# A change to a kernel

A Trainium2 kernel in raw Bass. Each change is traced through the code before it is run; then its result is given, and at the end why.

## The inputs

From the reference program:

~~~python
D_MODEL = 1024
BATCH = 1
SEQ = 256
DEPTH = 2
N_A_LAYERS = DEPTH // 2
N_B_LAYERS = DEPTH - N_A_LAYERS
PLE_DIM = 256
D_FF = 2816
EPS = 1e-6
N_SUBNORMS = 8
MLSTM_HEADS = 4
MLSTM_DV = D_MODEL // MLSTM_HEADS
MLSTM_DK = MLSTM_DV // 2
MLSTM_CHUNK = 128
MLSTM_QK_W = MLSTM_HEADS * MLSTM_DK
MLSTM_IN = 2 * MLSTM_QK_W + 2 * D_MODEL + 2 * MLSTM_HEADS
DIFF_HEAD_DIM = 64
DIFF_HEADS = D_MODEL // (2 * DIFF_HEAD_DIM)
Q_BLOCK = 128
DEPTH_2 = 1
D_CONV = D_MODEL
CONV_WIDTH = 3
N_HEADS = 16
HEAD_DIM = 64
D_ATTN = N_HEADS * HEAD_DIM
ATTN_PATTERNS = ((128, 1), (512, 4), (2048, 16))
QB = 128
IN_COLS = 4 * D_CONV + 4 * D_ATTN + 2 * D_MODEL
_drawn_inputs = setup_inputs
def setup_inputs(seed=0):
    out = dict(first_inputs(seed))
    for name, value in second_inputs(seed + 1).items():
        if name != "x":
            out[name + "_2"] = value
    return out
def setup_inputs(seed=0):
    import zlib
    import numpy as np
    out = dict(_drawn_inputs(seed))
    spreads = {}
    factors = {'norm_g_2': 8.0, 'b_merge_2': 42.401, 'final_g_2': 7.35, 'w_out_attn_2': 3.569}
    for name, (base, spread) in spreads.items():
        noise = np.random.default_rng([zlib.crc32(name.encode()), seed]).standard_normal(out[name].shape)
        drawn = base * np.exp(spread * noise) if base else spread * noise
        out[name] = jnp.asarray(drawn.astype(out[name].dtype))
    for name, factor in factors.items():
        out[name] = (out[name] * factor).astype(out[name].dtype)
    return out
~~~

## The kernel

This version passes the check below. Parts that the changes do not touch are left out, as marked.

~~~python
import math
from contextlib import ExitStack
import numpy as np
import concourse.bass as bass
from concourse import mybir
F32 = mybir.dt.float32
F32R = mybir.dt.float32r
BF16 = mybir.dt.bfloat16
I32 = mybir.dt.int32
ALU = mybir.AluOpType
ACT = mybir.ActivationFunctionType
AX = mybir.AxisListType.X
P = 128
TILES = 2
D = 1024
KT = D // P
# ... lines 17 to 27 left out
MH, MDK, MDV = 4, 128, 256
DH = 8
# ... lines 30 to 33 left out
_N = dict(F0=FFN_SLOTS, MI=12, MO=4, F1=FFN_SLOTS, P0=5, KV=8, F2=FFN_SLOTS, DQ=4, DO=4,
# ... lines 35 to 41 left out
T = {k: i for i, k in enumerate(("F0", "MI", "MO", "F1", "P0", "KV", "F2", "DQ", "DO", "F3", "P1",
                                 "HI", "HC", "HA", "HO"))}
PRE = dict(F0=0, MI=1, F1=2, P0=3, KV=4, F2=4, DQ=5, F3=6, P1=7, HI=8)
POST = dict(F0=0, MO=1, F1=2, P0=3, F2=4, DO=5, F3=6, P1=7)
FINAL_SUM = 17
FFN_NO = dict(F0=0, F1=1, F2=2, F3=3)
GAIN = dict(F0=0, MI=16, F1=32, P0=48, F2=64, DQ=80, F3=96, P1=112, KV=128, HI=136)
CONVW = 144
H_ORDER = [8, 9, 10, 11, 12, 13, 0, 4, 1, 5, 6, 2, 7, 3, 14, 15, 16, 17, 18, 19]
# ... lines 51 to 56 stand in the diff
class At:
    def __init__(self, s, turn=None):
        self.s, self.turn = s, turn
        self.raw, self.spl = s % NRAW, s % NSPL
    def plus(self, n):
        return At(self.s + n, self.turn)
    def count(self, n=0):
        return self.s + 1 + n if self.turn is None else self.turn * NSPL + (self.s + 1 + n)
    def raw_count(self):
        base = 32 * (self.s // NRAW + 1)
        return base if self.turn is None else self.turn * (32 * NSPL // NRAW) + base
def psum_units(u):
    return u + 1 - (4 if u >= 4 * T["HC"] else 0)
def program(nc, A, out):
    ctx = ExitStack()
    with ctx:
        def sb(name, shape, dt=F32):
            return ctx.enter_context(nc.sbuf_tensor(name, shape, dt))
        def sem(name):
            return ctx.enter_context(nc.semaphore(name))
# ... lines 77 to 85 left out
        x = sb("x_res", [P, TILES, D])
        scaled = sb("scaled", [P, 2, 512])
        squares = sb("squares", [P, D], BF16)
        ident = sb("ident", [P, P])
# ... lines 90 to 115 left out
        gain_bc = area(0, D)
# ... lines 117 to 119 left out
        gate_sb = area(3072, TILES, D)
        hb = area(5120, TILES, D)
        p_nat = area(5120, TILES, 256)
        kT = area(11776, 8, 256)
        v_sh = area(9728, TILES, D)
        kn = area(3072, TILES, D)
        qn = area(2048, TILES, D)
# ... lines 127 to 132 left out
        subln = area(9500, P)
        dstat = area(9632, 2, 16)
        hstat = area(9664, 64)
# ... lines 136 to 139 left out
        m_v = area(6144, TILES, D)
        m_sig = area(8192, TILES, D)
        m_h = area(10240, TILES, D)
        m_am = area(12288, TILES, 512)
        m_PT = (area(3584, 512), area(13312, 512))
        m_C = area(2048, D)
# ... lines 146 to 148 left out
        (m_e, m_l, m_lf, m_b, m_a, m_mx, m_negmx, m_last, m_lrow, m_exp0, m_exp1, m_den, m_rden, m_hssq, m_hmean,
# ... lines 150 to 155 left out
        h_s = area(6144, 2, TILES, 512)
# ... lines 157 to 177 left out
        acc = ctx.enter_context(nc.psum_tensor("acc", [P, TILES, D], F32))
        gu = ctx.enter_context(nc.psum_tensor("gu", [P, TILES, 512], F32))
        tb = ctx.enter_context(nc.psum_tensor("tb", [P, 2, 512], F32))
# ... lines 181 to 223 left out
        def tok(t):
            return slice(t * P, (t + 1) * P)
# ... lines 226 to 256 left out
        m_num_in_psum = sem("m_num_in_psum")
        m_h_ready = sem("m_h_ready")
# ... lines 259 to 273 left out
        d_o_ready = sem("d_o_ready")
        d_y_ready = sem("d_y_ready")
        h_evac = sem("h_evac")
        h_pl_in_psum = sem("h_pl_in_psum")
        h_pl_ready = sem("h_pl_ready")
# ... lines 279 to 288 left out
        h_z_ready = sem("h_z_ready")
# ... lines 290 to 297 left out
        def _(sp):
            def small_loads():
# ... lines 300 to 307 left out
                sp.dma_start(bg_bc[:], A["mlstm_b_gates"].broadcast_to([P, 8])).then_inc(wg_landed, 16)
# ... lines 309 to 379 left out
        def _(pool):
            pool.memset(ident[:], 0.0).then_inc(consts_ready, 1)
# ... lines 382 to 413 left out
        def _(act):
            linked = [0]
            def link(ins):
                linked[0] += 1
                ins.then_inc(act_link, 1)
                act.wait_ge(act_link, linked[0])
# ... lines 420 to 513 left out
            def p_hi(layer):
                act.wait_ge(pt_in_psum, layer + 1)
                nc.scalar.copy(pT_hi[:], (acc[:, 1, 0:512], tb[:, 1, :])[layer].rearrange("p (k c) -> p k c", k=2)
                               ).then_inc(pt_hi_ready, 1)
            def ple(name, layer, following):
                m, s0 = PRE[name], S[name]
                ahead(At(s0 + 1))
                def gate(t):
                    act.wait_ge(rstd_ready, 2 * m + t + 1)
                    for c in range(2):
                        act.wait_ge((tile0_used, slot_used)[t], s0 + 1 + 2 * c + 2)
                        nc.scalar.activation(gate_sb[:, t, 512 * c:512 * c + 512], (gu, tb)[c][:, t, :],
# ... lines 526 to 542 left out
            def mlstm():
# ... lines 544 to 566 left out
                for w in range(4):
                    act.wait_ge(m_pl_in_psum, w + 1)
                    dst = (m_qT, m_kT)[w // 2][:, :, tok(w % 2)]
                    nc.scalar.copy(dst, tb[:, w % 2, :].rearrange("p (h c) -> p h c", h=MH)
# ... lines 571 to 581 left out
                def turned_p(t):
                    act.wait_ge(m_pt_in_psum, t + 1)
                    nc.scalar.copy(m_PT[t], tb[:, t, :]).then_inc(m_pt_ready, 1)
                def head_sums(t):
                    act.wait_ge(m_h_ready, t + 1)
                    for h in range(MH):
                        ins = nc.scalar.activation(squares[:, MDV * h:MDV * h + MDV],
                                                   m_h[:, t, MDV * h:MDV * h + MDV], ACT.Square,
                                                   accum_out=m_hssq[:, 4 * t + h:4 * t + h + 1])
                    ins.then_inc(m_hsums, 1)
                    act.wait_ge(m_hsums, t + 1)
                output_gate(4, 0)
# ... lines 594 to 601 stand in the diff
                t_hi("MO", 0)
                t_hi("MO", 1)
                load_gain(A["norm_g"][0, 3])
                out_linear("MO", "F1")
            def diff():
# ... lines 607 to 611 left out
                for w in range(4):
# ... lines 613 to 615 left out
                    nc.scalar.copy(qT[:, 4 * (w % 2):4 * (w % 2) + 4, tok(w // 2)],
                                   tb[:, w % 2, :].rearrange("p (k c) -> p k c", k=4)).then_inc(d_pl_ready, 1)
                for step in range(DH + 3):
                    h = step
                    if h < DH:
# ... lines 621 to 629 left out
                    if 0 <= h < DH:
# ... lines 631 to 633 left out
                        nc.scalar.copy(difT[:, h % 2, :], acc[:, 0, 512 * (h % 2):512 * (h % 2) + LCOLS]
                                       ).then_inc(d_dt_ready, 1)
                    h = step - 3
                    if 0 <= h < DH:
                        act.wait_ge(d_o_in_psum, h + 1)
                        src = acc[:, 1, 512 * (h % 2):512 * (h % 2) + 2 * P].rearrange("p (t c) -> p t c", t=2)
                        nc.scalar.copy(qn[:, :, tok(h)], src)
                        if h:
                            act.wait_ge(d_o_ready, h)
                        for t in range(TILES):
                            ins = nc.scalar.activation(squares[:, tok(t)], src[:, t, :], ACT.Square,
                                                       accum_out=hstat[:, DH * t + h:DH * t + h + 1])
                        ins.then_inc(d_o_ready, 1)
                act.wait_ge(d_o_ready, DH)
                t_hi("DO", 0)
                t_hi("DO", 1)
                out_linear("DO", "F3")
            def hybrid():
# ... lines 652 to 655 left out
                def step(k):
# ... lines 657 to 666 left out
                    if 0 <= h < AH:
# ... lines 668 to 670 left out
                        nc.scalar.copy(h_pT[:, h % 2, :], tb[:, 0, 0:LCOLS]).then_inc(h_pt_ready, 1)
                def units(c):
                    dst = H_UNITS[c]
                    for t in range(TILES):
                        w = H_UNIT_NO[c] + t
                        act.wait_ge(h_pl_in_psum, w + 1)
                        nc.scalar.copy(dst[:, :, tok(t)], tb[:, 1, :].rearrange("p (k c) -> p k c", k=4)
                                       ).then_inc(h_pl_ready, 1)
                steps = 0
                for c in range(20):
                    for j in range(2):
                        if c + j and c < 18:
                            ahead(At(s0 + 2 * c + j))
                        if H_UNITS.get(H_UNITS_AT.get((c, j))) is not None:
                            units(H_UNITS_AT[c, j])
# ... lines 686 to 688 left out
                    if c in (10, 12, 14, 15):
                        for t in range(TILES):
                            act.wait_ge((tile0_used, slot_used)[t], s0 + 2 * c + 2)
                            act.wait_ge(h_pl_in_psum, H_S_FREE[c] + t)
                            nc.scalar.activation(h_s[:, H_PLACE[c], t, :], acc[:, t, 512 * (c % 2):512 * (c % 2) + 512],
                                                 ACT.Silu, scale=r(t)).then_inc(h_silu, 1)
                    if c == 15:
                        act.wait_ge(h_conv, 1)
                        act.dma_start(h_bm, A["b_merge_2"].broadcast_to([P, 2 * D])).then_inc(h_bm_landed, 16)
# ... lines 698 to 705 left out
                for t in range(TILES):
                    act.wait_ge((tile0_used, slot_used)[t], S["HC"])
                    act.wait_ge(h_z_ready, 4)
# ... lines 709 to 782 left out
            act.dma_start(subln, A["diff_subln"].broadcast_to([P, P])).then_inc(d_landed, 16)
# ... lines 784 to 792 left out
        def _(dve):
            linked = [0]
            def link(ins):
                linked[0] += 1
                ins.then_inc(dve_link, 1)
                dve.wait_ge(dve_link, linked[0])
# ... lines 799 to 816 left out
            def t_units(q, t):
                def scale(u):
                    dve.wait_ge(t_in_psum, psum_units(u))
                    if u >= 2:
                        dve.wait_ge(t_lo_ready, u - 1)
                    dst, src = scaled[:, u % 2, :], t_bank(q, t, u % 2)
                    if q in GAIN:
                        v.tensor_tensor(dst.rearrange("p (k c) -> p k c", k=4),
                                        src.rearrange("p (k c) -> p k c", k=4),
                                        gain_of(q, u % 2), ALU.mult).then_inc(t_scaled, 1)
                    else:
                        v.tensor_copy(dst, src).then_inc(t_scaled, 1)
                def low(u):
                    half = u % 2
                    dve.wait_ge(t_hi_ready, u + 1)
                    to = (slice(4 * half, 4 * half + 4), tok(t))
                    v.tensor_tensor(xT_lo[:, to[0], to[1]], scaled[:, u % 2, :].rearrange("p (k c) -> p k c", k=4),
                                    xT_hi[:, to[0], to[1]].bitcast(F32), ALU.subtract).then_inc(t_lo_ready, 1)
                u0 = 4 * T[q] + 2 * t
                scale(u0)
                scale(u0 + 1)
                low(u0)
                low(u0 + 1)
# ... lines 840 to 845 left out
            def boundary(name, gain_no, weight, src, last_slot, following, before=None, between=None):
                n = POST[name]
                dve.wait_ge(gain_landed, 16 * gain_no)
                for t in range(TILES):
# ... lines 850 to 855 left out
                    for half in range(2):
                        cols = slice(512 * half, 512 * half + 512)
# ... lines 858 to 863 left out
                        v.scalar_tensor_tensor(x[:, t, cols], ytmp[:, half, :], weight * ZS, x[:, t, cols],
                                               ALU.mult, ALU.add).then_inc(x_ready, 1)
# ... lines 866 to 907 left out
            def ple(name, layer, gain_no, following):
                def gated(t):
                    dve.wait_ge(gate_ready, 4 * layer + 2 * t + 2)
                    v.tensor_tensor(hb[:, t, :], acc[:, t, :], gate_sb[:, t, :], ALU.mult).then_inc(hb_ready, 1)
                    dve.wait_ge(hb_ready, 2 * layer + t + 1)
                boundary(name, gain_no, 1.0, hb, None, following, before=gated)
            def mlstm():
# ... lines 915 to 929 left out
                for t in range(TILES):
                    ins = v.scalar_tensor_tensor(m_g[:, t, :], tb[:, 1, 8 * t:8 * t + 8], r(t), bg_bc[:],
                                                 ALU.mult, ALU.add)
# ... lines 933 to 941 left out
                link(v.tensor_copy(m_b, tb[:, 1, 16:24]))
                link(v.tensor_tensor(m_a.rearrange("p (t h) -> p t h", t=2), li,
                                     m_b.rearrange("p (t h) -> p t h", t=2), ALU.subtract))
                def diag(t):
                    v.tensor_tensor(m_diag.rearrange("p (h c) -> p h c", h=MH),
                                    ident[:].unsqueeze(1).broadcast_to([P, MH, P]),
                                    m_a[:, 4 * t:4 * t + 4].unsqueeze(2).broadcast_to([P, MH, P]),
                                    ALU.mult).then_inc(m_diag_ready, 1)
                def causal_max(t):
                    dve.wait_ge(m_spread, t + 1)
                    link(v.tensor_tensor(m_am[:, t, :].rearrange("p (h c) -> p h c", h=MH),
                                         tb[:, 0, :].rearrange("p (h c) -> p h c", h=MH),
                                         causal[:, 0:P].unsqueeze(1).broadcast_to([P, MH, P]), ALU.add))
# ... lines 955 to 965 left out
                link(v.tensor_copy(m_lrow, tb[:, 1, 24:32]))
                link(v.tensor_tensor(m_prev, m_lrow[:, 0:4], m_lrow[:, 4:8], ALU.add))
# ... lines 968 to 975 left out
                v.tensor_tensor(m_ksc.rearrange("p (h c) -> p h c", h=MH),
                                m_kn[:, 0, :].rearrange("p (h c) -> p h c", h=MH),
                                m_exp0[:, 4:8].unsqueeze(2).broadcast_to([P, MH, P]), ALU.mult
                                ).then_inc(m_ksc_ready, 1)
                def heads(ap):
                    return ap.rearrange("p (h c) -> p h c", h=MH)
                def per_head(ap):
                    return ap.unsqueeze(2).broadcast_to([P, MH, MDV])
                def weigh(t):
                    dve.wait_ge(m_scores_in_psum, t + 1)
                    dve.wait_ge(m_w_ready, t + 1)
                    link(v.tensor_tensor(m_am[:, t, :], tb[:, t, :], m_am[:, t, :], ALU.mult))
                    v.tensor_reduce(m_den[:, 4 * t:4 * t + 4], heads(m_am[:, t, :]), AX, ALU.add
# ... lines 989 to 991 left out
                v.tensor_copy(m_n, acc[:, 1, 512:516]).then_inc(m_state_ready, 1)
                dve.wait_ge(m_inter_in_psum, 1)
                dve.wait_ge(m_exped, 2)
                v.tensor_tensor(m_qn_den, acc[:, 1, 516:520], m_exp1[:, 4:8], ALU.mult).then_inc(m_qn_den_ready, 1)
                dve.wait_ge(m_inter_in_psum, 2)
                link(v.tensor_tensor(heads(m_h[:, 1, :]), gu[:].rearrange("p a (b c) -> p (a b) c", b=2),
                                     per_head(m_exp1[:, 4:8]), ALU.mult))
                weigh(1)
                dve.wait_ge(m_p_ready, 2)
                link(v.tensor_tensor(m_den[:, 4:8], m_den[:, 4:8], m_qn_den, ALU.add))
                link(v.scalar_tensor_tensor(m_den, m_den, -1.0, m_den, ALU.mult, ALU.max))
                link(v.tensor_tensor(m_den[:, 0:4], m_den[:, 0:4], m_exp0[:, 0:4], ALU.max))
                link(v.tensor_tensor(m_den[:, 4:8], m_den[:, 4:8], m_exp1[:, 0:4], ALU.max))
                link(v.reciprocal(m_rden, m_den))
# ... lines 1006 to 1018 stand in the diff
                    c = slice(4 * t, 4 * t + 4)
                    rsqrt_steps(m_hssq[:, c], m_hmean[:, c], m_hz[:, c], nt_[:, 0:4], 1.0 / MDV)
                    link(v.tensor_scalar(m_hz[:, c], m_hz[:, c], ZS, None, ALU.mult))
                    for h in range(MH):
                        cols = slice(MDV * h, MDV * h + MDV)
                        ins = v.scalar_tensor_tensor(m_h[:, t, cols], m_h[:, t, cols],
                                                     m_hz[:, 4 * t + h:4 * t + h + 1], gain_bc[:, cols],
                                                     ALU.mult, ALU.mult)
# ... lines 1027 to 1032 stand in the diff
                m, s0 = PRE["DQ"], S["DQ"]
                dve.wait_ge(d_landed, 32)
                for a in range(2):
                    link(v.tensor_tensor(lamv[:, 128 * a:128 * a + 64], lamv[:, 128 * a:128 * a + 64],
                                         lamv[:, 128 * a + 64:128 * a + 128], ALU.mult))
                v.tensor_reduce(lamp[:, 0:2], lamv.rearrange("p (a d) -> p a d", a=2)[:, :, 0:64], AX, ALU.add
# ... lines 1039 to 1041 left out
                link(v.tensor_scalar(lamp[:, 5:6], lamp[:, 4:5], -LAM0, None, ALU.add))
                dve.wait_ge(rstd_ready, 2 * m + 2)
                for t in range(TILES):
                    dve.wait_ge((tile0_used, slot_used)[t], s0 + 4)
                    v.tensor_scalar(qn[:, t, :], acc[:, t, :], rstd[:, 2 * m + t:2 * m + t + 1], 0.125,
                                    ALU.mult, ALU.mult).then_inc(d_qn_ready, 1)
                for step in range(DH + 1):
                    h = step
                    if h < DH:
# ... lines 1051 to 1054 left out
                        for t in range(TILES):
                            for a in range(2):
                                cols = slice(P * t, P * t + P * (t + 1))
                                i = 4 + 2 * t + a
                                v.tensor_tensor_reduce(s[:, LCOLS * a + P * t:LCOLS * a + P * t + P * (t + 1)],
                                                       (tb, gu)[a][:, h % 2, cols], causal[:, cols], -1.0, 3.0e38,
                                                       ALU.add, ALU.min, st[:, i:i + 1]).then_inc(d_negmax, 1)
                    h = step - 1
                    if h >= 0:
# ... lines 1064 to 1070 left out
                        d = dif[:, h % 2, :]
                        v.tensor_scalar(d[:, 0:P], s[:, 0:P], st[:, 12:13], None, ALU.mult)
                        link(v.tensor_scalar(d[:, P:LCOLS], s[:, P:LCOLS], st[:, 14:15], None, ALU.mult))
                        v.scalar_tensor_tensor(d[:, 0:P], s[:, LCOLS:LCOLS + P], st[:, 13:14], d[:, 0:P],
# ... lines 1075 to 1091 stand in the diff
                dve.wait_ge(rstd_ready, 2 * m + 2)
                def r(t):
                    return rstd[:, 2 * m + t:2 * m + t + 1]
                def bank(c, t):
                    return acc[:, t, 512 * (c % 2):512 * (c % 2) + 512]
                def step(k):
                    h = k
                    if h < AH:
# ... lines 1100 to 1103 left out
                        link(v.scalar_tensor_tensor(s, rel[:], 2.0 ** (-8.0 * (h + 1) / AH), gu[:, h % 2, 0:LCOLS],
                                                    ALU.mult, ALU.add))
# ... lines 1106 to 1109 left out
                    if 0 <= h < AH:
                        dve.wait_ge(h_exped, h + 1)
                        s = h_sc[:, h % 2, :]
                        v.tensor_tensor_reduce(s[:, 0:P], s[:, 0:P], times[:, 0:P], 1.0, 0.0, ALU.mult, ALU.add,
                                               h_den[:, h % 4, 0:1])
                        link(v.tensor_tensor_reduce(s[:, P:LCOLS], s[:, P:LCOLS], times[:, P:LCOLS], 1.0, 0.0,
                                                    ALU.mult, ALU.add, h_den[:, h % 4, 1:2]))
                        v.reciprocal(h_rden[:, h % 4, :], h_den[:, h % 4, :]).then_inc(h_p_ready, 1)
                    h = k - 3
                    if 0 <= h < AH:
                        dve.wait_ge(h_pv_in_psum, h + 1)
                        at = AD * (h % 2)
                        v.tensor_tensor(h_o[:, h // 2, :, at:at + AD],
                                        gu[:, h % 2, LCOLS:512].rearrange("p (t c) -> p t c", t=2),
                                        h_rden[:, h % 4, :].unsqueeze(2).broadcast_to([P, TILES, AD]), ALU.mult
                                        ).then_inc(h_o_ready, 1)
                def take(c):
                    for t in range(TILES):
                        dve.wait_ge((tile0_used, slot_used)[t], s0 + 2 * c + 2)
                        if c in H_S_FREE:
                            dve.wait_ge(h_pl_in_psum, H_S_FREE[c] + t)
                        s = h_s[:, H_PLACE[c], t, :] if c in H_PLACE else None
                        if c < 2:
                            ins = v.tensor_scalar(s, bank(c, t), r(t), float(AD) ** -0.5, ALU.mult, ALU.mult)
                        elif c < 4 or c in (6, 8):
                            ins = v.tensor_scalar(s, bank(c, t), r(t), None, ALU.mult)
                        elif c < 6:
                            ins = v.tensor_scalar(h_v[:, t, 512 * (c - 4):512 * (c - 4) + 512], bank(c, t), r(t),
                                                  None, ALU.mult)
                        elif c in (7, 9):
                            ins = v.scalar_tensor_tensor(s, bank(c, t), r(t), s, ALU.mult, ALU.mult)
                        else:
# ... lines 1142 to 1150 stand in the diff
                        link(v.scalar_tensor_tensor(z[:, 1:256], u[:, 0:255], w[1], z[:, 1:256], ALU.mult, ALU.add))
                        ins = v.scalar_tensor_tensor(z[:, 2:256], u[:, 0:254], w[0], z[:, 2:256], ALU.mult, ALU.add)
                        if k == 7:
                            ins.then_inc(h_conv, 1)
                        else:
                            link(ins)
                def z_units(c):
                    half = (c - 11) // 2
                    dve.wait_ge(h_conv, 1)
                    for t in range(TILES):
                        dve.wait_ge(h_pl_in_psum, H_UNIT_NO[c] + t + 1)
                        z = h_zT[:, 4 * half:4 * half + 4, tok(t)]
                        v.tensor_tensor(z, tb[:, 1, :].rearrange("p (k c) -> p k c", k=4), z, ALU.mult
                                        ).then_inc(h_z_ready, 1)
                def gate_before_sigmoid(c, t):
# ... lines 1166 to 1168 left out
                    v.scalar_tensor_tensor(g, bank(c, t), r(t), h_bm[:, 512 * (c - 16):512 * (c - 16) + 512],
                                           ALU.mult, ALU.add).then_inc(h_gpre, 1)
                steps = 0
                for c in range(18):
                    for j in range(2):
                        if H_UNITS_AT.get((c, j)) in (11, 13):
                            z_units(c - 1)
# ... lines 1176 to 1183 stand in the diff
                        dve.wait_ge(h_o_ready, AH)
                        for t in range(TILES):
                            dve.wait_ge(h_silu, H_SILU[c] - 1 + t)
                            o = h_o[:, 4 * (c - 14):4 * (c - 14) + 4, t, :]
                            v.tensor_tensor(o, o, h_s[:, H_PLACE[c], t, :].rearrange("p (k c) -> p k c", k=4),
                                            ALU.mult).then_inc(h_gated, 1)
                    elif c in (16, 17):
                        for t in range(TILES):
                            gate_before_sigmoid(c, t)
                for t in range(TILES):
                    gate_before_sigmoid(18, t)
                    gate_before_sigmoid(19, t)
                    for half in range(2):
                        dve.wait_ge(t_hi_ready, 4 * T["HC"] + 2 * t + half + 1)
                        at = (slice(4 * half, 4 * half + 4), tok(t))
# ... lines 1199 to 1201 left out
                for t in range(TILES):
                    dve.wait_ge((tile0_used, slot_used)[t], S["HC"] + 4)
                    for half, src in enumerate((gu, tb)):
                        cols = slice(512 * half, 512 * half + 512)
                        ins = v.tensor_tensor(h_m[:, t, cols], src[:, t, :], h_gc[:, t, cols], ALU.mult)
                    link(ins)
                    t_units("HA", t)
                for t in range(TILES):
                    dve.wait_ge(h_sig, 4 + t + 1)
                    dve.wait_ge((tile0_used, slot_used)[t], S["HA"] + 4)
                    link(v.tensor_tensor(h_ga[:, t, :], acc[:, t, :], h_ga[:, t, :], ALU.mult))
                    v.tensor_tensor(h_m[:, t, :], h_m[:, t, :], h_ga[:, t, :], ALU.add).then_inc(h_m_ready, 1)
                    t_units("HO", t)
                dve.wait_ge(f_gain_landed, 16)
                for t in range(TILES):
                    dve.wait_ge((tile0_used, slot_used)[t], S["HO"] + 4)
                    for half, src in enumerate((gu, tb)):
                        cols = slice(512 * half, 512 * half + 512)
                        v.tensor_tensor(x[:, t, cols], src[:, t, :], x[:, t, cols], ALU.add
# ... lines 1221 to 1226 left out
            def build_tables():
# ... lines 1228 to 1231 left out
                link(v.tensor_scalar(fdist, iota_i, -256.0, None, ALU.add))
# ... lines 1233 to 1235 left out
                link(v.tensor_tensor(m4, m4, m16, ALU.add))
                link(v.tensor_tensor(m4, m4, fwin, ALU.add))
# ... lines 1238 to 1248 left out
            v.tensor_copy(gcol[:, 0:P], acc[:, 0, 0:P]).then_inc(gcol_ready, 1)
            dve.wait_ge(gcol_ready, 1)
            t_units("F0", 0)
            dve.wait_ge(lo_ready, 1)
            first_lo(At(1))
            t_units("F0", 1)
# ... lines 1255 to 1257 left out
            v.tensor_copy(gcol[:, P:168], acc[:, 0, 512:552]).then_inc(gcol_ready, 1)
# ... lines 1259 to 1284 left out
        def _(pe):
# ... lines 1286 to 1288 left out
            def across_tile(slot, half, t, out, q=None):
                pe.wait_ge(lo_ready, slot.count())
                if q:
                    has_t(q, t, half)
                for k in range(4):
                    wh = w_hi[:, slot.spl, 512 * k:512 * k + 512]
                    wl = w_lo[:, slot.spl, 512 * k:512 * k + 512]
                    xh, xl = xT_hi[:, 4 * half + k, tok(t)], xT_lo[:, 4 * half + k, tok(t)]
                    mm(out, xh, wh, start=(half == 0 and k == 0), stop=False)
                    mm(out, xh, wl, start=False, stop=False)
                    last = mm(out, xl, wh, start=False, stop=(half == 1 and k == 3))
                last.then_inc((tile0_used, slot_used)[t], 1)
            def across(slot, half, outs):
                for t in range(TILES):
                    across_tile(slot, half, t, outs[t])
# ... lines 1304 to 1327 left out
            def t_units(q, t, src, wait, halves=(0, 1)):
                for half in halves:
                    u = 4 * T[q] + 2 * t + half
                    wait(half)
                    if psum_units(u) > 2:
                        pe.wait_ge(t_scaled, psum_units(u) - 2)
                    for k in range(4):
                        ins = nc.tensor.transpose(t_bank(q, t, half)[:, tok(k)], src(4 * half + k), ident[:])
                    ins.then_inc(t_in_psum, 1)
            def t_of_x(name, t, halves=(0, 1)):
# ... lines 1338 to 1343 left out
                t_units(name, t, lambda k: x[:, t, tok(k)], wait, halves)
# ... lines 1345 to 1403 left out
            def acc_outs(c, t):
                return acc[:, t, 512 * c:512 * c + 512]
# ... lines 1406 to 1427 left out
            def mlstm():
                s0 = S["MI"]
                def chunk(c, amid={}):
                    if c >= 3:
                        pe.wait_ge(m_copied, 2 * (c - 3) + 2)
                    for i in range(2 * TILES):
                        across_tile(At(s0 + 2 * c + i // 2), i // 2, i % 2, pair(c, i % 2))
# ... lines 1435 to 1438 left out
                for t in range(TILES):
                    o = tb[:, 1, 8 * t:8 * t + 8]
# ... lines 1441 to 1445 left out
                def cumulate():
                    pe.wait_ge(m_logf, 1)
                    mm(tb[:, 1, 16:24], upto[:], m_lf, start=True, stop=True).then_inc(m_cum, 1)
                chunk(2, {1: cumulate})
                def spread(t):
# ... lines 1451 to 1453 left out
                    mm(tb[:, 0, :], ones[:], m_diag, start=True, stop=True).then_inc(m_spread, 1)
# ... lines 1455 to 1457 left out
                mm(tb[:, 1, 24:32], last_row[:], m_last, start=True, stop=True).then_inc(m_last_in_psum, 1)
                spread(1)
                pe.wait_ge(m_last_in_psum, 1)
                def turn_qk(i):
                    pe.wait_ge(m_am_ready, 2)
                    for w in (2 * i, 2 * i + 1):
                        if i:
                            pe.wait_ge(m_pl_ready, w - 1)
                        for h in range(MH):
                            ins = nc.tensor.transpose(tb[:, w % 2, tok(h)], (m_qn, m_kn)[i][:, w % 2, tok(h)],
                                                      ident[:])
                        ins.then_inc(m_pl_in_psum, 1)
                def scores(t):
                    pe.wait_ge(m_pl_ready, 3 + t)
                    for h in range(MH):
                        ins = mm(tb[:, t, tok(h)], m_qT[:, h, tok(t)], m_kT[:, h, tok(t)], start=True, stop=True)
                    ins.then_inc(m_scores_in_psum, 1)
                def turn_weighted(t):
                    pe.wait_ge(m_p_ready, t + 1)
                    for h in range(MH):
                        ins = nc.tensor.transpose(tb[:, t, tok(h)], m_am[:, t, tok(h)], ident[:])
                    ins.then_inc(m_pt_in_psum, 1)
                def numerator(t, dst):
# ... lines 1481 to 1484 left out
                    ins.then_inc(m_num_in_psum, 1)
                cs = gu[:].rearrange("p a (b c) -> p (a b) c", b=2)
                def state():
# ... lines 1488 to 1493 left out
                    for h in range(MH):
                        ins = mm(acc[:, 1, 512 + h:513 + h], m_ksc[:, tok(h)], ones[:, 0:1], start=True, stop=True)
                    ins.then_inc(m_state_in_psum, 1)
                def on_state():
                    pe.wait_ge(m_pl_ready, 4)
                    pe.wait_ge(m_state_ready, 2)
                    for h in range(MH):
                        ins = mm(acc[:, 1, 516 + h:517 + h], m_qT[:, h, tok(1)], m_n[:, h:h + 1],
# ... lines 1502 to 1519 left out
                def second_numerator():
                    pe.wait_ge(m_o_gate, 2)
                    numerator(1, lambda h: acc[:, h // 2, MDV * (h % 2):MDV * (h % 2) + MDV])
                chunk(4, {0: lambda: turn_qk(0), 1: lambda: turn_qk(1), 2: scores_and_state,
                          3: on_state_and_scores})
                chunk(5, {0: first_numerator, 1: second_numerator})
# ... lines 1526 to 1531 stand in the diff
                    pe.wait_ge(d_qn_ready, t + 1)
                    for w in (2 * t, 2 * t + 1):
                        if t:
                            pe.wait_ge(d_pl_ready, w - 1)
                        for k in range(4):
                            ins = nc.tensor.transpose(tb[:, w % 2, tok(k)], qn[:, t, tok(4 * (w % 2) + k)], ident[:])
                        ins.then_inc(d_pl_in_psum, 1)
                by_tile(S["DQ"], 4, "DQ", acc_outs, (lambda: t_of_x("DQ", 1), lambda: turn_q(0)))
                turn_q(1)
                pe.wait_ge(d_pl_ready, 4)
                for step in range(DH + 3):
                    h = step
                    if h < DH:
                        if h >= 2:
                            pe.wait_ge(d_negmax, 4 * (h - 1))
                        for t in range(TILES):
                            for a in range(2):
                                b = slice(64 * a, 64 * a + 64)
                                o = (tb, gu)[a][:, h % 2, P * t:P * t + P * (t + 1)]
# ... lines 1551 to 1553 left out
                    if 0 <= h < DH:
# ... lines 1555 to 1557 left out
                        for i in range(3):
                            ins = nc.tensor.transpose(acc[:, 0, 512 * (h % 2) + P * i:512 * (h % 2) + P * i + P],
                                                      dif[:, h % 2, tok(i)], ident[:])
                        ins.then_inc(d_dt_in_psum, 1)
                    h = step - 3
                    if 0 <= h < DH:
                        pe.wait_ge(d_dt_ready, h + 1)
                        if h >= 2:
                            pe.wait_ge(d_o_ready, h - 1)
                        o = acc[:, 1, 512 * (h % 2):512 * (h % 2) + 2 * P]
# ... lines 1568 to 1571 left out
                def t_of_o(t):
                    t_units("DO", t, lambda k: qn[:, t, tok(k)], lambda half: pe.wait_ge(d_y_ready, t + 1))
                t_of_o(0)
                by_tile(S["DO"], 4, "DO", acc_outs, (lambda: t_of_o(1), lambda: t_of_x("F3", 0)))
            def hybrid():
                s0 = S["HI"]
                def step(k):
                    h = k
                    if h < AH:
                        if h == 0:
                            pe.wait_ge(h_pl_ready, 8)
# ... lines 1583 to 1586 left out
                        b = slice(AD * (h % 2), AD * (h % 2) + AD)
# ... lines 1588 to 1592 left out
                    if 0 <= h < AH:
# ... lines 1594 to 1596 left out
                        for i in range(3):
                            ins = nc.tensor.transpose(tb[:, 0, tok(i)], h_sc[:, h % 2, tok(i)], ident[:])
                        ins.then_inc(h_pt_in_psum, 1)
                    h = k - 3
                    if 0 <= h < AH:
# ... lines 1602 to 1606 left out
                        o = gu[:, h % 2, LCOLS:512]
                        pt = h_pT[:, h % 2, :]
                        vc = slice(AD * h, AD * h + AD)
                        mm(o[:, 0:AD], pt[:, 0:P], h_v[:, 0, vc], start=True, stop=True)
# ... lines 1611 to 1627 stand in the diff
                    if c - 2 in H_EVAC:
                        pe.wait_ge(h_evac, H_EVAC[c - 2])
# ... lines 1630 to 1639 stand in the diff
                pe.wait_ge(h_gpre, 4)
                by_tile(s0 + 36, 4, None, acc_outs, (None, None))
                def t_of_a(t):
# ... lines 1643 to 1645 left out
                    t_units("HA", t, lambda k: h_o[:, k, t, :], wait)
                def t_of_m(t):
                    t_units("HO", t, lambda k: h_m[:, t, tok(k)], lambda half: pe.wait_ge(h_m_ready, t + 1))
                def gu_tb(c, t):
                    return (gu, tb)[c][:, t, :]
                pe.wait_ge(h_o_ready, AH)
                pe.wait_ge(h_z_ready, 4)
                by_tile(S["HC"], 4, "HC", gu_tb, (None, lambda: t_of_a(0)))
                by_tile(S["HA"], 4, "HA", acc_outs, (lambda: t_of_a(1), lambda: t_of_m(0)))
                by_tile(S["HO"], 4, "HO", gu_tb, (lambda: t_of_m(1), None))
            def turn_gains(part):
                if part == 1:
                    pe.wait_ge(rows1_landed, 16)
                    nc.tensor.transpose(acc[:, 0, 0:P], rows1, ident[:]).then_inc(gcol_in_psum, 1)
                else:
                    pe.wait_ge(rows2_landed, 16 * 3)
                    nc.tensor.transpose(acc[:, 0, 512:552], rows2[0:40], ident[0:40, 0:40]
# ... lines 1663 to 1671 left out
            def turn_keys(t):
                pe.wait_ge(kv_copied, 4)
                for w in (2 * t, 2 * t + 1):
                    if t:
                        pe.wait_ge(kt_ready, w - 1)
                    for k in range(4):
                        ins = nc.tensor.transpose(acc[:, w % 2, tok(k)], kn[:, t, tok(4 * (w % 2) + k)], ident[:])
# ... lines 1679 to 1712 left out
~~~

## The check

Each version is built for the chip and then run in the instruction-level simulator with its race detector on. The run must end, and the outputs must be finite and agree with the reference within bounds. A version can fail by a data race, a semaphore race, a deadlock, NaN or inf, wrong values, a read of memory that it has not written, or a refusal by the build. The simulator fills memory that was never written with NaN and refuses most reads of bytes that still belong to an earlier tile.

## Change 1, to the kernel above

~~~diff
--- before.py
+++ after.py
@@ -51,6 +51,7 @@
 H_UNIT_NO = {0: 0, 1: 2, 2: 4, 3: 6, 7: 8, 9: 10, 11: 12, 13: 14}
 H_PLACE = {0: 0, 1: 1, 2: 0, 3: 1, 6: 0, 7: 0, 8: 1, 9: 1, 10: 0, 11: 0, 12: 1, 13: 1, 14: 0, 15: 1}
 H_S_FREE = {2: 1, 3: 3, 6: 5, 8: 7, 10: 9, 12: 11, 14: 13, 15: 15}
+H_CONVOLVE = {(10, 1): (0, 1, 2), (11, 0): (3, 4, 5), (11, 1): (6, 7)}
 H_UNITS_AT = {(2, 0): 0, (2, 1): 1, (3, 0): 2, (4, 0): 3, (8, 0): 7, (10, 0): 9, (12, 0): 11, (14, 0): 13}
 H_EVAC = {**{c: 2 * c + 2 for c in range(10)}, 11: 22, 13: 24}
 H_SILU = {10: 2, 12: 4, 14: 6, 15: 8}
@@ -594,8 +595,8 @@
                 turned_p(0)
                 output_gate(4, 1)
                 turned_p(1)
+                head_sums(0)
                 ahead(At(s0 + 11))
-                head_sums(0)
                 output_gate(5, 0)
                 head_sums(1)
                 output_gate(5, 1)
@@ -1006,13 +1007,14 @@
                 dve.wait_ge(m_num_in_psum, 1)
                 v.tensor_tensor(heads(m_h[:, 0, :]), gu[:].rearrange("p a (b c) -> p (a b) c", b=2),
                                 per_head(m_rden[:, 0:4]), ALU.mult).then_inc(m_h_ready, 1)
-                dve.wait_ge(m_num_in_psum, 2)
-                for half in range(2):
-                    h1 = m_h[:, 1, 512 * half:512 * half + 512]
-                    ins = v.tensor_tensor(h1, acc[:, half, 0:512], h1, ALU.add)
-                link(ins)
-                v.tensor_tensor(heads(m_h[:, 1, :]), heads(m_h[:, 1, :]), per_head(m_rden[:, 4:8]), ALU.mult
-                                ).then_inc(m_h_ready, 1)
+                def second_h():
+                    dve.wait_ge(m_num_in_psum, 2)
+                    for half in range(2):
+                        h1 = m_h[:, 1, 512 * half:512 * half + 512]
+                        ins = v.tensor_tensor(h1, acc[:, half, 0:512], h1, ALU.add)
+                    link(ins)
+                    v.tensor_tensor(heads(m_h[:, 1, :]), heads(m_h[:, 1, :]), per_head(m_rden[:, 4:8]), ALU.mult
+                                    ).then_inc(m_h_ready, 1)
                 dve.wait_ge(gain_landed, 16 * 2)
                 for t in range(TILES):
                     dve.wait_ge(m_hsums, t + 1)
@@ -1027,6 +1029,8 @@
                     link(ins)
                     dve.wait_ge(m_o_gate, 3 + t)
                     v.tensor_tensor(m_h[:, t, :], m_h[:, t, :], m_sig[:, t, :], ALU.mult).then_inc(m_y_ready, 1)
+                    if t == 0:
+                        second_h()
                     t_units("MO", t)
                 boundary("MO", 3, 1.0, acc, S["MO"] + 3, "F1")
             def diff():
@@ -1075,17 +1079,22 @@
                                                ALU.mult, ALU.add)
                         v.scalar_tensor_tensor(d[:, P:LCOLS], s[:, LCOLS + P:2 * LCOLS], st[:, 15:16], d[:, P:LCOLS],
                                                ALU.mult, ALU.add).then_inc(d_dif_ready, 1)
+                def gained(cols, heads):
+                    for t in range(TILES):
+                        y = qn[:, t, cols].rearrange("p (h c) -> p h c", h=heads)
+                        ins = v.tensor_tensor(y, y, subln.unsqueeze(1).broadcast_to([P, heads, P]), ALU.mult)
+                    return ins
+                dve.wait_ge(d_o_ready, DH - 1)
+                gained(slice(0, D - P), DH - 1)
                 dve.wait_ge(d_o_ready, DH)
+                link(gained(slice(D - P, D), 1))
                 rsqrt_steps(hstat[:, 0:16], hstat[:, 16:32], hstat[:, 32:48], hstat[:, 48:64], 1.0 / P)
                 link(v.tensor_scalar(hstat[:, 32:48], hstat[:, 32:48], ZS * (1.0 - LAM0), None, ALU.mult))
                 for t in range(TILES):
                     y = qn[:, t, :].rearrange("p (h c) -> p h c", h=DH)
-                    link(v.tensor_tensor(y, y, hstat[:, 32 + DH * t:32 + DH * t + DH].unsqueeze(2)
-                                         .broadcast_to([P, DH, P]), ALU.mult))
-                    v.tensor_tensor(y, y, subln.unsqueeze(1).broadcast_to([P, DH, P]), ALU.mult
-                                    ).then_inc(d_y_ready, 1)
-                t_units("DO", 0)
-                t_units("DO", 1)
+                    v.tensor_tensor(y, y, hstat[:, 32 + DH * t:32 + DH * t + DH].unsqueeze(2)
+                                    .broadcast_to([P, DH, P]), ALU.mult).then_inc(d_y_ready, 1)
+                    t_units("DO", t)
                 boundary("DO", 7, 1.0, acc, S["DO"] + 3, "F3")
             def hybrid():
                 m, s0 = PRE["HI"], S["HI"]
@@ -1142,9 +1151,9 @@
                             dve.wait_ge(h_silu, H_SILU[c - 1] - 1 + t)
                             ins = v.scalar_tensor_tensor(s, bank(c, t), r(t), s, ALU.mult, ALU.mult)
                         ins.then_inc(h_evac, 1)
-                def convolve():
+                def convolve(features):
                     dve.wait_ge(h_pl_ready, 12)
-                    for k in range(8):
+                    for k in features:
                         z, u = h_zT[:, k, :], h_uT[:, k, :]
                         w = [gcol[:, CONVW + 8 * i + k:CONVW + 8 * i + k + 1] for i in range(3)]
                         link(v.tensor_scalar(z, u, w[2], None, ALU.mult))
@@ -1176,8 +1185,8 @@
                         if c >= 5 and steps < AH + 3:
                             step(steps)
                             steps += 1
-                        if c == 10 and j == 1:
-                            convolve()
+                        if (c, j) in H_CONVOLVE:
+                            convolve(H_CONVOLVE[c, j])
                     if c < 10 or c in (11, 13):
                         take(c)
                     elif c in (14, 15):
@@ -1526,6 +1535,7 @@
                 def t_of_h(t):
                     t_units("MO", t, lambda k: m_h[:, t, tok(k)], lambda half: pe.wait_ge(m_y_ready, t + 1))
                 t_of_h(0)
+                pe.wait_ge(m_h_ready, 2)
                 by_tile(S["MO"], 4, "MO", acc_outs, (lambda: t_of_h(1), lambda: t_of_x("F1", 0)))
             def diff():
                 def turn_q(t):
@@ -1611,17 +1621,16 @@
                         mm(o[:, AD:2 * AD], pt[:, P:2 * P], h_v[:, 0, vc], start=True, stop=False)
                         mm(o[:, AD:2 * AD], pt[:, 2 * P:3 * P], h_v[:, 1, vc], start=False, stop=True
                            ).then_inc(h_pv_in_psum, 1)
-                def units(c):
+                def unit(c, t):
                     pe.wait_ge(h_evac, H_EVAC[c])
-                    for t in range(TILES):
-                        w = H_UNIT_NO[c] + t
-                        if 0 < w <= 12:
-                            pe.wait_ge(h_pl_ready, w)
-                        elif w > 12:
-                            pe.wait_ge(h_z_ready, w - 12)
-                        for k in range(4):
-                            ins = nc.tensor.transpose(tb[:, 1, tok(k)], h_s[:, H_PLACE[c], t, tok(k)], ident[:])
-                        ins.then_inc(h_pl_in_psum, 1)
+                    w = H_UNIT_NO[c] + t
+                    if 0 < w <= 12:
+                        pe.wait_ge(h_pl_ready, w)
+                    elif w > 12:
+                        pe.wait_ge(h_z_ready, w - 12)
+                    for k in range(4):
+                        ins = nc.tensor.transpose(tb[:, 1, tok(k)], h_s[:, H_PLACE[c], t, tok(k)], ident[:])
+                    ins.then_inc(h_pl_in_psum, 1)
                 by_tile(s0, 4, "HI", acc_outs, (lambda: t_of_x("HI", 1), None))
                 steps = 0
                 for c in range(2, 18):
@@ -1630,10 +1639,10 @@
                     elif c - 2 in H_SILU:
                         pe.wait_ge(h_silu, H_SILU[c - 2])
                     for j in range(2):
-                        across(At(s0 + 2 * c + j), j, [acc[:, t, 512 * (c % 2):512 * (c % 2) + 512]
-                                                       for t in range(TILES)])
-                        if (c, j) in H_UNITS_AT:
-                            units(H_UNITS_AT[c, j])
+                        for t in range(TILES):
+                            across_tile(At(s0 + 2 * c + j), j, t, acc_outs(c % 2, t))
+                            if (c, j) in H_UNITS_AT:
+                                unit(H_UNITS_AT[c, j], t)
                         if c >= 5 and steps < AH + 3:
                             step(steps)
                             steps += 1
~~~

### Trace

1. Hunks in order, without judgement.
   - New table `H_CONVOLVE` spreads eight features over three places.
   - ACT, mLSTM: `head_sums(0)` now precedes `ahead(At(s0 + 11))`.
   - DVE, mLSTM: the second tile's `m_h` work becomes `second_h()`, called after `m_y_ready` 1 and before `t_units("MO", 0)`. It reads `acc[:, half, 0:512]` and increments `m_h_ready`.
   - DVE, diff: `subln` is multiplied into `qn` before the rstd, heads 0 to 6 after `d_o_ready` 7 and head 7 after 8; `t_units("DO", t)` joins the loop.
   - DVE, hybrid: `convolve(features)` is called in three parts.
   - PE: `pe.wait_ge(m_h_ready, 2)` is added after `t_of_h(0)`.
   - PE, hybrid: `units(c)` becomes `unit(c, t)`, issued after each `across_tile`; banks are `acc` and `tb[:, 1]`.

2. Can `head_sums(0)` before `ahead(At(s0 + 11))` form a cycle? It waits for `m_h_ready` 1, which DVE gives after `m_num_in_psum` 1. PE gives that in `chunk(5, {0: first_numerator, ...})`, keyed to i=0. The slot is `At(s0 + 2 * c + i // 2)`, so s0+10 serves i=0,1 and s0+11 first serves i=2. The body of `first_numerator` is left out, but in the old order `turned_p(1)` already came ahead of the call `ahead(At(s0 + 11))`. DVE's denominators are built before `m_h_ready` 1 and need scores from chunk 4. No printed line makes the first numerator need slot s0+11.

3. The new DVE order around `second_h`. For t=0: wait `m_hsums` 1, normalise, wait `m_o_gate` 3, increment `m_y_ready` to 1, then `second_h`, then `t_units("MO", 0)`.
   - ACT runs head_sums(0), ahead(11), output_gate(5,0), head_sums(1), output_gate(5,1), t_hi MO. Gates (4,0), (4,1), (5,0) bring `m_o_gate` to 3 before head_sums(1), so DVE passes without needing head_sums(1).
   - PE reaches i=2 of chunk 5 through `second_numerator`, which waits for `m_o_gate` 2, given by gates 4. It does not wait for `second_h`.
   - head_sums(1) waits for `m_h_ready` 2 from `second_h`. `low(u)` in `t_units` waits for `t_hi_ready`, which ACT gives only after head_sums(1). Since `second_h` stands before `t_units`, DVE has already issued it. A call placed after `t_units` would have hung; this one does not.
   - t=1 waits for `m_hsums` 2, hence for `m_h_ready` 2, so `m_h[:, 1, :]` is complete when normalised.

4. Who may overwrite `acc[:, half, 0:512]` while `second_h` reads it? Formerly `m_y_ready` 1 came after that read; now it comes before, so PE may issue `t_of_h(0)` at the same time.
   - `by_tile(S["MO"], ..., acc_outs, ...)` writes all four `acc` banks. The new `pe.wait_ge(m_h_ready, 2)` precedes it. The increment sits on the last multiply of `second_h`, after `link(ins)` on the reads. That closes the matmuls.
   - `t_of_h(0)` precedes the wait and writes `t_bank("MO", 0, half)`. The definition of `t_bank` is left out. MO's own t=1 and F1's t=0 transposes are issued while `acc_outs` fills, so those are pointed away from `acc`. For MO t=0 the bank is not printed. This is a residual doubt, not a finding.
   - Chunk 5's banks, `pair(5, t)`, are not printed either, but the overlap of that chunk with `second_h`'s reads is not new.

5. Are data hazards inside `second_h` kept? `m_h[:, 1, :]` was linked when first written from `gu`; `m_rden` was linked; the addition is linked before the multiply. The skill on VectorE says that the DRAIN does not make a same-engine read-after-write safe; here a semaphore wait stands at each one. The neighbouring multiply writes `m_h[:, 0, :]`, which is disjoint.

6. diff: is `qn` complete for heads 0 to 6 at `d_o_ready` 7? Head h on ACT copies `qn[:, :, tok(h)]`, then for h>0 waits for `d_o_ready` h, then squares and increments. The value 7 means heads 0..6, whose copies were issued earlier on that FIFO queue. After head 6's own copy comes the square that carries the increment; head 7's copy was covered the same way by 8. `gained(slice(0, 896), 7)` touches columns 0..895 of each tile; ACT may still write 896..1023. These are disjoint bytes, though interleaved between tiles.
   - Could the statistic be spoiled? Squares read `src`, a PSUM view, not `qn`. So gain before rstd gives the same product in another rounding order.
   - `subln` is covered by `d_landed` 32 at the top of `diff`.
   - Shapes: [P,7,128] against a broadcast [P,7,128], and [P,1,128] for the last. Both operands are SBUF tensors at partition 0.
   - The final `gained` is linked, then `rsqrt_steps` and a linked scale follow, so the rstd multiply sees finished `qn` and `hstat`.

7. The DO loop: y0, `d_y_ready` 1, `t_units("DO", 0)`, y1, `d_y_ready` 2, `t_units("DO", 1)`. PE's `t_of_o(0)` needs only 1. ACT's `t_hi("DO", 0)` needs units scaled by DVE. `t_of_o(1)` sits inside `by_tile` and needs 2, which comes after DVE's t=0 units; those need only `t_of_o(0)` and ACT's `t_hi("DO", 0)`. The order is acyclic. y1 writes tile 1 of `qn`; PE's `t_of_o(0)` reads tile 0.

8. The split convolution. The keys give 0,1,2 / 3,4,5 / 6,7: each k once, k=7 last. Every k below 7 ends in `link(ins)`, so `h_conv` on k=7 still means all eight are finished. `h_pl_ready` 12 comes from units 9 (w=10,11) at (10, 0).
   - First consumer: `z_units(11)` at (12, 0) waits for `h_conv`. The parts end at (11, 1).
   - ACT's `h_bm` load waits for `h_conv` at c=15. `take(11)` now follows convolve parts and steps 12, 13, whose PE sides are at c=11, ahead of PE's wait for `h_evac` 22. No cycle.
   - The overlay lines for `h_uT` are left out; the only printed load ordered on it is `h_bm`.

9. PE units, run by hand.
   - (2,0): slot s0+4 tile 0, `unit(0,0)` with `h_evac` 2, no other wait, `h_pl_in_psum` 1; tile 1, `unit(0,1)` waits `h_pl_ready` 1, giving 2. ACT copies each in turn after its `ahead(At(s0+4))`.
   - (2,1): `unit(1,0)` waits `h_evac` 4. `take(1)` needs counts s0+4, already reached in the opening `by_tile`.
   - (8,0): `h_evac` 16 from `take(7)`, which needs s0+16, reached at the end of c=7, and DVE steps 4, 5, whose PE sides are issued at c=7.
   - (12,0): `h_evac` 22; w=12 waits `h_pl_ready` 12, w=13 waits `h_z_ready` 1 from DVE's multiply of the first half of `z_units`.
   - (14,0): `h_evac` 24; w=14,15 wait `h_z_ready` 2 and 3. All are reachable.

10. Do the units disturb open accumulations? `acc_outs(c % 2, t)` equals the old slice. The unit's transposes write only `tb[:, 1]`. The Trainium skill's PSUM page says that `first_mm` clears one bank by the written quadrants, so open `acc` groups keep their bits. Steps use `tb[:, 0]` and `gu`. `h_s` reuse in `take` still counts units through `H_S_FREE[c] + t`, and the order of w is unchanged.

11. Weighing. No cycle, unordered pair or changed value follows from the printed lines. The riskiest new access is `second_h`'s read of `acc` after `m_y_ready` 1; `pe.wait_ge(m_h_ready, 2)` closes it for the MO matmuls, with the unprinted `t_bank("MO", 0, half)` as the remaining doubt, which would show as a race. The forecast is a pass.

Verdict before the run: it passes the check (chance of passing: 86 in 100).

### Result

The version passed the check.

## Why change 1 passed

A near version deadlocked:

~~~text
DeadlockException: Deadlock detected!
simulate(): machine quiescent with 26 timeline(s) still parked — deadlock:
  core 0 I-1244: parked on SemWait { wait: SyncWait { sync_type: semaphore, id: 170, ant_name: Some("m_h_ready"), wait_mode: sem_ge_imm, wait_value: Some(2), wait_reg: None }, receive_overhead_ns: 8 }
  core 0 I-244: parked on SemWait { wait: SyncWait { sync_type: semaphore, id: 104, ant_name: Some("lo_ready"), wait_mode: sem_ge_imm, wait_value: Some(50), wait_reg: None }, receive_overhead_ns: 0 }
[cut]
~~~

From that version to this one:

~~~diff
--- before.py
+++ after.py
@@ -52,4 +52,5 @@
 H_PLACE = {0: 0, 1: 1, 2: 0, 3: 1, 6: 0, 7: 0, 8: 1, 9: 1, 10: 0, 11: 0, 12: 1, 13: 1, 14: 0, 15: 1}
 H_S_FREE = {2: 1, 3: 3, 6: 5, 8: 7, 10: 9, 12: 11, 14: 13, 15: 15}
+H_CONVOLVE = {(10, 1): (0, 1, 2), (11, 0): (3, 4, 5), (11, 1): (6, 7)}
 H_UNITS_AT = {(2, 0): 0, (2, 1): 1, (3, 0): 2, (4, 0): 3, (8, 0): 7, (10, 0): 9, (12, 0): 11, (14, 0): 13}
 H_EVAC = {**{c: 2 * c + 2 for c in range(10)}, 11: 22, 13: 24}
@@ -1017,6 +1018,4 @@
                 dve.wait_ge(gain_landed, 16 * 2)
                 for t in range(TILES):
-                    if t:
-                        second_h()
                     dve.wait_ge(m_hsums, t + 1)
                     c = slice(4 * t, 4 * t + 4)
@@ -1031,4 +1030,6 @@
                     dve.wait_ge(m_o_gate, 3 + t)
                     v.tensor_tensor(m_h[:, t, :], m_h[:, t, :], m_sig[:, t, :], ALU.mult).then_inc(m_y_ready, 1)
+                    if t == 0:
+                        second_h()
                     t_units("MO", t)
                 boundary("MO", 3, 1.0, acc, S["MO"] + 3, "F1")
@@ -1151,7 +1152,7 @@
                             ins = v.scalar_tensor_tensor(s, bank(c, t), r(t), s, ALU.mult, ALU.mult)
                         ins.then_inc(h_evac, 1)
-                def convolve():
+                def convolve(features):
                     dve.wait_ge(h_pl_ready, 12)
-                    for k in range(8):
+                    for k in features:
                         z, u = h_zT[:, k, :], h_uT[:, k, :]
                         w = [gcol[:, CONVW + 8 * i + k:CONVW + 8 * i + k + 1] for i in range(3)]
@@ -1185,6 +1186,6 @@
                             step(steps)
                             steps += 1
-                        if c == 10 and j == 1:
-                            convolve()
+                        if (c, j) in H_CONVOLVE:
+                            convolve(H_CONVOLVE[c, j])
                     if c < 10 or c in (11, 13):
                         take(c)
~~~

It could break most easily where `second_h()` is called. ACT runs `head_sums(1)`, which needs `m_h_ready` 2, before `t_hi("MO", 0)`. On DVE, `low(u)` inside `t_units("MO", 0)` waits for `t_hi_ready`. `second_h()` gives the second `m_h_ready`, so DVE must issue it before those `low` calls. Here `if t == 0: second_h()` stands between the `m_y_ready` increment and `t_units("MO", t)`, and it needs nothing from either: `m_num_in_psum` 2 comes from PE's chunk 5.

The near version called it under `if t:`, after tile 0's `t_units`. DVE then waits for ACT's high parts, ACT waits for `m_h_ready` 2, and DVE never reaches the call. The message shows I-1244 parked on `m_h_ready` with value 2. It does not name the engine: ACT's `head_sums(1)` and PE's `pe.wait_ge(m_h_ready, 2)` both wait for that value, and both likely stay parked. The `lo_ready` 50 wait is likely a consequence.

The other differences only split the convolution. The deciding rule comes from the code: an engine cannot pass its own wait to reach the increment on which that wait depends. The PE wait also keeps the MO matmuls off the `acc` halves that `second_h` reads.

The trace in hindsight. The forecast was right. Step 3 decided it: it traced `low(u)` to `t_hi_ready`, on to `head_sums(1)` and back to `second_h`, and said "A call placed after `t_units` would have hung", which is what the near version's run shows. Step 2 rests on the left-out body of `first_numerator`, step 4 on the left-out `t_bank` and `pair`, step 8 on the left-out overlay lines, and step 9 on the left-out `ahead`. The pass settles step 4's doubt over `t_bank("MO", 0, half)` for the simulator's race detector; on a chip it is not run.

To carry over. When a block holding an increment is moved later on one engine, list every wait that the engine now meets before it, and follow each through the other engines' program order to see whether it needs that same increment.
